# A change to a kernel

A Trainium2 kernel in Tile for eight cores. Each change is traced through the code before it is run; then its result is given, and at the end why.

## The inputs

From the reference program:

~~~python
D_MODEL = 1024
BATCH = 1
SEQ = 2048
DEPTH = 1
D_MIX = D_MODEL
A_HEADS = 4
A_HEAD_DIM = 128
A_WIDTH = A_HEADS * A_HEAD_DIM
CONV_K = 4
CHUNK = 64
B_Q_HEADS = 8
B_KV_HEADS = 2
B_HEAD_DIM = 64
B_GROUP = B_Q_HEADS // B_KV_HEADS
B_WIDTH = B_Q_HEADS * B_HEAD_DIM
B_KV_WIDTH = B_KV_HEADS * B_HEAD_DIM
WINDOW = 128
BLOCK = 128
IN_SIZES = (A_WIDTH, A_WIDTH, A_WIDTH, A_WIDTH, A_HEADS, A_HEADS,
            B_WIDTH, B_KV_WIDTH, B_KV_WIDTH, B_WIDTH)
IN_COLS = sum(IN_SIZES)
DEEPNORM_ALPHA = (2 * DEPTH) ** 0.25
DEEPNORM_BETA = (8 * DEPTH) ** -0.25
LN_EPS = 1e-5
RMS_EPS = 1e-6
L2_EPS = 1e-6
kernel_name = "hybrid_deltanet_swa_sink_alibi_deepnorm"
_drawn_inputs = setup_float32
def setup_float32(seed: int = 0) -> dict:
    key = jax.random.key(0)
    ks = jax.random.split(key, 10)
    x = jax.random.normal(ks[0], (BATCH, SEQ, D_MODEL), jnp.float32)
    col_scale = np.concatenate([
        np.ones(2 * A_WIDTH), np.full(A_WIDTH, DEEPNORM_BETA), np.ones(A_WIDTH + 2 * A_HEADS),
        np.ones(B_WIDTH + B_KV_WIDTH), np.full(B_KV_WIDTH, DEEPNORM_BETA), np.ones(B_WIDTH)]).astype(np.float32)
    w_in = jax.random.normal(ks[1], (DEPTH, D_MODEL, IN_COLS), jnp.float32) * (D_MODEL ** -0.5) * jnp.asarray(col_scale)
    conv_w = jax.random.normal(ks[2], (DEPTH, CONV_K, 3 * A_WIDTH), jnp.float32) * (CONV_K ** -0.5)
    a_log = jnp.log(jax.random.uniform(ks[3], (DEPTH, A_HEADS), jnp.float32, 1.0, 16.0))
    dt = jnp.exp(jax.random.uniform(ks[4], (DEPTH, A_HEADS), jnp.float32, math.log(1e-3), math.log(1e-1)))
    dt_bias = dt + jnp.log(-jnp.expm1(-dt))
    norm_w = 1.0 + 0.02 * jax.random.normal(ks[5], (DEPTH, A_HEAD_DIM), jnp.float32)
    sinks = 0.5 * jax.random.normal(ks[6], (DEPTH, B_Q_HEADS), jnp.float32)
    w_out = jax.random.normal(ks[7], (DEPTH, D_MIX, D_MODEL), jnp.float32) * (D_MIX ** -0.5) * DEEPNORM_BETA
    ln_g = 1.0 + 0.02 * jax.random.normal(ks[8], (DEPTH, D_MODEL), jnp.float32)
    ln_b = 0.02 * jax.random.normal(ks[9], (DEPTH, D_MODEL), jnp.float32)
    return {"x": x, "w_in": w_in, "conv_w": conv_w, "a_log": a_log, "dt_bias": dt_bias,
            "norm_w": norm_w, "sinks": sinks, "w_out": w_out, "ln_g": ln_g, "ln_b": ln_b}
def setup_float32(seed=0):
    import zlib
    import numpy as np
    out = dict(_drawn_inputs(seed))
    spreads = {}
    factors = {'norm_w': 23.83, 'sinks': 36.698, 'ln_g': 8.98, 'ln_b': 8.558}
    for name, (base, spread) in spreads.items():
        noise = np.random.default_rng([zlib.crc32(name.encode()), seed]).standard_normal(out[name].shape)
        drawn = base * np.exp(spread * noise) if base else spread * noise
        out[name] = __import__('jax').numpy.asarray(drawn.astype(out[name].dtype))
    for name, factor in factors.items():
        out[name] = (out[name] * factor).astype(out[name].dtype)
    return out
def setup_inputs():
    return {k: jnp.asarray(v).astype(jnp.bfloat16) for k, v in setup_float32(0).items()}
~~~

## The kernel

This version passes the check below.

~~~python
import contextlib
import numpy as np
import ml_dtypes
import concourse.bass as bass
import concourse.tile as tile
from concourse import mybir
from concourse.libnrt import PhysicalAddress
from concourse.replica_groups import get_dma_mask_from_physical, logical_to_physical_core_id
BF = mybir.dt.bfloat16
F32 = mybir.dt.float32
ACT = mybir.ActivationFunctionType
ALU = mybir.AluOpType
AX = mybir.AxisListType
PS = bass.MemoryType.PSUM
ALPHA = 2.0 ** 0.25
C_Q, C_K, C_V, C_ZA, C_B, C_QB, C_KB, C_VB, C_ZB, C_END = 0, 512, 1024, 1536, 2048, 2056, 2568, 2696, 2824, 3336
def input_shard_spec():
    return {}
def _tables():
    bf = ml_dtypes.bfloat16
    i = np.arange(128)
    lev = np.zeros((128, 5, 32), np.float32)
    s, c = (i % 32)[:, None], np.arange(32)[None, :]
    for n in range(5):
        b = 1 << n
        lev[:, n] = (s // (2 * b) == c // (2 * b)) & ((s // b) % 2 == 0) & ((c // b) % 2 == 1)
    q, k = i[:, None], i[None, :]
    big = -2.0 ** 30
    prev = np.where(k > q, -(q + 128.0 - k), big)
    cur = np.where(k <= q, -(q - k + 0.0), big)
    none = np.full((128, 128), big)
    dist = np.concatenate([np.concatenate([none, cur], 1), np.concatenate([prev, cur], 1)])
    return dict(lev=lev.astype(bf), dist=dist.astype(bf),
                flag=np.concatenate([np.zeros((128, 1)), np.ones((128, 1))]).astype(np.float32))
def kernel(tc, ins, outs):
    nc = tc.nc
    dram = {k: nc.inline_tensor(np.ascontiguousarray(v), name="tbl_" + k) for k, v in _tables().items()}
    x, w_in, conv_w = ins["x"], ins["w_in"], ins["conv_w"]
    out = outs[0]
    pid = nc.partition_id()
    PE, DVE, AC, PL, SP = nc.tensor, nc.vector, nc.scalar, nc.gpsimd, nc.sync
    with contextlib.ExitStack() as st:
        cst = st.enter_context(tc.tile_pool(name="cst", bufs=1))
        wk = st.enter_context(tc.tile_pool(name="wk", bufs=2))
        ps = st.enter_context(tc.tile_pool(name="ps", bufs=2, space=PS))
        pj = st.enter_context(tc.tile_pool(name="pj", bufs=4, space=PS))
        def P(tag, shape, name, dt=F32):
            if tag == "pj":
                return pj.tile(shape, dt, tag=tag, name=name)
            return ps.tile(shape, dt, tag=tag, name=name)
        def C(shape, name, dt=BF):
            return cst.tile(shape, dt, name=name)
        wo = C([128, 8, 1024], "wo")
        big = C([128, 4096], "big")
        AC.preload_act_table_set("natural_log_exp_and_others")
        w_sb = C([128, 8, C_END], "w_sb")
        wv = w_in[0].rearrange("(k p) c -> p k c", p=128)
        def wload(c0, c1):
            SP.dma_start(w_sb[:, :, c0:c1], wv[:, :, c0:c1])
        cw = C([48, 128], "cw")
        AC.dma_start(cw[:], conv_w[0].rearrange("j (t p) -> (j t) p", p=128))
        w_ab = C([128, 8, 8], "w_ab")
        AC.dma_start(w_ab[:], wv[:, :, C_B:C_B + 8])
        wload(C_K, C_K + 256)
        x_nat = C([128, 3, 1024], "x_nat")
        xr = x[0]
        for b in range(2):
            SP.dma_start(x_nat[:, 1 + b, :], xr[bass.ds(pid * 256 + 128 * b, 128), :])
        start = nc.s_assert_within((pid > 0) * (pid * 256 - 128), 0, 1664)
        SP.dma_start(x_nat[:, 0, :], xr[bass.ds(start, 128), :])
        def bcast(src, n, name, eng):
            t = C([128, n], name)
            eng.dma_start(t[:], src.partition_broadcast(128))
            return t
        alog = bcast(ins["a_log"][0], 4, "alog", AC)
        dtb = bcast(ins["dt_bias"][0], 4, "dtb", AC)
        sinks = bcast(ins["sinks"][0], 8, "sinks", AC)
        nw = C([128, 1], "nw")
        AC.dma_start(nw[:], ins["norm_w"][0].rearrange("(p o) -> p o", o=1))
        flag = C([128, 1], "flag", F32)
        SP.dma_start(flag[:], dram["flag"][bass.ds((pid > 0) * 128, 128), :])
        wload(C_K + 256, C_V)
        lev = C([128, 5, 32], "lev")
        SP.dma_start(lev[:], dram["lev"][:])
        for c0 in (C_V, C_V + 256):
            wload(c0, c0 + 256)
        wload(C_KB, C_ZB)
        wload(C_QB, C_KB)
        dist = C([128, 2, 256], "dist")
        SP.dma_start(dist[:, 1], dram["dist"][128:256, :])
        SP.dma_start(dist[:, 0], dram["dist"][bass.ds((pid > 0) * 128, 128), :])
        wload(C_ZB, C_END)
        wload(C_ZA, C_B)
        wload(C_Q, C_Q + 512)
        wov = ins["w_out"][0].rearrange("(t p) d -> p t d", p=128)
        SP.dma_start(wo[:, 4:8], wov[:, 4:8])
        lng = bcast(ins["ln_g"][0], 1024, "lng", SP)
        lnb = bcast(ins["ln_b"][0], 1024, "lnb", SP)
        st.enter_context(tc.manual_schedule(engines={mybir.EngineType.PE, mybir.EngineType.Activation}))
        onesb = C([128, 128], "onesb")
        DVE.memset(onesb[:], 1.0)
        identb = C([128, 128], "identb")
        PL.affine_select(identb[:], onesb[:], [[1, 128]], ALU.is_equal, 0.0, base=0, channel_multiplier=-1)
        utri = C([128, 128], "utri")
        PL.affine_select(utri[:], onesb[:], [[1, 128]], ALU.is_ge, 0.0, base=0, channel_multiplier=-1)
        maskn = C([128, 128], "maskn", F32)
        PL.memset(maskn[:], 0.0)
        PL.affine_select(maskn[:], maskn[:], [[1, 128]], ALU.is_ge, -1e30, base=0, channel_multiplier=-1)
        meanb = C([128, 128], "meanb")
        DVE.memset(meanb[:], 1.0 / 128)
        zerob = C([128, 512], "zerob")
        DVE.memset(zerob[:], 0.0)
        eps = C([128, 3], "eps", F32)
        for j, v in enumerate((1e-6, 1e-5, 5.12e-10)):
            DVE.memset(eps[:, j:j + 1], v)
        Um = C([128, 8, 128], "Um")
        PL.memset(Um[:], 0.0)
        T64 = C([128, 8, 64], "T64")
        PL.memset(T64[:], 0.0)
        Ic = C([128, 32], "Ic")
        for q in range(4):
            qs = slice(32 * q, 32 * q + 32)
            PL.tensor_copy(Ic[qs], identb[qs, qs])
        vbb = C([128, 3, 2, 65], "vbb")
        PL.memset(vbb[:], 1.0)
        swap = C([128, 128], "swap")
        PL.tensor_copy(swap[:, 0:64], identb[:, 64:128])
        PL.tensor_copy(swap[:, 64:128], identb[:, 0:64])
        pwarm = P("pj", [128, 512], "pwarm")
        def warm(n):
            for _ in range(n):
                PE.matmul(pwarm[:], zerob[:, 0:128], zerob[:], start=True, stop=True)
        warm(7)
        pw = P("dn", [128, 48], "pw", BF)
        PE.transpose(pw[:], cw[:], identb[0:48, 0:48])
        cwT = C([128, 48], "cwT")
        DVE.tensor_copy(cwT[:], pw[:])
        diag_kv = wo[:, 0:4].rearrange("p t d -> p (t d)").rearrange("p (t j m) -> p t j m", t=8, j=4)
        diag_q = C([128, 4, 4, 128], "diag_q")
        def diag(t):
            return diag_q[:, t] if t < 4 else diag_kv[:, t - 4]
        cwf = C([128, 48], "cwf", F32)
        DVE.tensor_copy(cwf[:], pw[:])
        for t in (4, 5, 6, 7):
            cv = cwT[:].rearrange("p (j t) -> p t j", j=4)[:, t].unsqueeze(2).to_broadcast([128, 4, 128])
            DVE.tensor_tensor(diag(t), identb[:].unsqueeze(1).to_broadcast([128, 4, 128]), cv, ALU.mult)
        for t in (8, 9, 10, 11, 0, 1, 2, 3):
            for j in range(4):
                PL.tensor_scalar(diag(t)[:, j], identb[:], cwf[:, 12 * j + t:12 * j + t + 1], None, ALU.mult)
        bias = C([128, 2, 2, 2, 2, 256], "bias")
        def build_bias():
            for b in range(2):
                for h in range(8):
                    PL.tensor_scalar(bias[:, b, h // 4, h % 2, (h // 2) % 2], dist[:, b], 2.0 ** (-(h + 1)), None, ALU.mult)
        xT = C([128, 8, 384], "xT")
        for b in (1, 2, 0):
            for hf in range(2):
                pt = P(("dn", "po")[hf], [128, 4, 128], "pxt", BF)
                for k in range(4):
                    if k == 0:
                        warm(2 if b == 1 and hf == 0 else 1)
                    PE.transpose(pt[:, k], x_nat[:, b, 512 * hf + 128 * k:512 * hf + 128 * k + 128], identb[:])
                dst = xT[:, 4 * hf:4 * hf + 4, 128 * b:128 * b + 128]
                if b == 0:
                    if hf:
                        DVE.tensor_scalar(dst, pt[:], flag[:, 0:1], None, ALU.mult)
                    else:
                        AC.activation(dst, pt[:], ACT.Copy, scale=flag[:, 0:1])
                elif hf:
                    DVE.tensor_copy(dst, pt[:])
                else:
                    AC.copy(dst, pt[:])
        nsink = C([128, 8], "nsink", F32)
        nwf = C([128, 1], "nwf", F32)
        qkvT = C([128, 12, 256], "qkvT")
        sq = C([128, 4, 256], "sq")
        pend = []
        def finish(t, acc):
            e = wk.tile([128, 256], F32, name="ez")
            AC.activation(e[:], acc, ACT.Tanh, scale=0.5)
            DVE.scalar_tensor_tensor(qkvT[:, t], e[:], 1.0, acc, ALU.add, ALU.mult)
            if 4 <= t < 8:
                DVE.tensor_tensor(sq[:, t - 4], qkvT[:, t], qkvT[:, t], ALU.mult)
        def conv(t, hT):
            pc = P("pj", [128, 256], "pc")
            for j in range(4):
                PE.matmul(pc[:], diag(t)[:, j], hT[:, j:j + 256], start=j == 0, stop=j == 3)
            finish(t, pc[:])
        def flush():
            while pend:
                conv(*pend.pop(0))
        def proj(t):
            ph = P("pj", [128, 259], "ph")
            for k in range(8):
                PE.matmul(ph[:], w_sb[:, k, 128 * t:128 * t + 128], xT[:, k, 125:384], start=k == 0, stop=k == 7)
            flush()
            hT = wk.tile([128, 260], BF, name="hT")
            (AC.copy if t % 2 else DVE.tensor_copy)(hT[:, 0:259], ph[:])
            pend.append((t, hT))
        kb = C([128, 384], "kb")
        kw = C([128, 384], "kw")
        qb = C([128, 4, 256], "qb")
        gz = C([128, 8, 256], "gz")
        def f_kb():
            pk = P("pj", [128, 384], "pkb")
            for k in range(8):
                PE.matmul(pk[:], w_sb[:, k, C_KB:C_VB], xT[:, k, :], start=k == 0, stop=k == 7)
            flush()
            DVE.tensor_copy(kb[:], pk[:])
        def f_vb():
            pv = P("pj", [128, 3, 128], "pvb")
            for b in range(3):
                for k in range(8):
                    PE.matmul(pv[:, b], xT[:, k, 128 * b:128 * b + 128], w_sb[:, k, C_VB:C_ZB], start=k == 0, stop=k == 7)
            DVE.tensor_scalar(vbb[:, :, :, 0:64], pv[:].rearrange("p b (k d) -> p b k d", k=2), 0.5, None, ALU.mult)
            pk = P("pj", [128, 384], "pkw")
            PE.matmul(pk[:], swap[:], kb[:], start=True, stop=True)
            AC.copy(kw[:], pk[:])
        def f_qb(i):
            pq = P("pj", [128, 256], "pqb")
            for k in range(8):
                PE.matmul(pq[:], w_sb[:, k, C_QB + 128 * i:C_QB + 128 * i + 128], xT[:, k, 128:384], start=k == 0, stop=k == 7)
            AC.activation(qb[:, i], pq[:], ACT.Copy, scale=0.125)
        def f_z(t):
            pz = P("pj", [128, 256], "pzg")
            for k in range(8):
                c0 = C_ZA + 128 * t if t < 4 else C_ZB + 128 * (t - 4)
                PE.matmul(pz[:], w_sb[:, k, c0:c0 + 128], xT[:, k, 128:384], start=k == 0, stop=k == 7)
            flush()
            ez = wk.tile([128, 256], F32, name="ez")
            AC.activation(ez[:], pz[:], ACT.Tanh, scale=0.5)
            DVE.scalar_tensor_tensor(gz[:, t], ez[:], 1.0, pz[:], ALU.add, ALU.mult)
            if t < 4:
                PL.tensor_scalar(gz[:, t], gz[:, t], nwf[:, 0:1], None, ALU.mult)
        yT = C([128, 8, 256], "yT")
        swa = {}
        ytok = C([128, 2, 512], "ytok")
        def f_s(b, kv):
            swa[b, kv] = [wk.tile([128, 4, 256], BF, name="Pn"), wk.tile([128, 4], F32, name="nm"), None]
            Pn, nm, _ = swa[b, kv]
            ss = [P("pj", [128, 2, 256], "s") for _ in range(2)]
            for g in range(2):
                PE.matmul(ss[g][:], identb[:], bias[:, b, kv, g], start=True, stop=False)
            for i2 in range(2):
                for g in range(2):
                    ks = kb if g == kv else kw
                    PE.matmul(ss[g][:, i2], qb[64 * g:64 * g + 64, 2 * kv + i2, 128 * b:128 * b + 128], ks[64 * g:64 * g + 64, 128 * b:128 * b + 256], start=False, stop=i2 == 1)
            for g in range(2):
                j = 2 * g
                mx = wk.tile([128, 2], F32, name="mx")
                DVE.tensor_reduce(mx[:], ss[g][:], AX.X, ALU.max)
                DVE.scalar_tensor_tensor(nm[:, j:j + 2], mx[:], -1.0, nsink[:, 4 * kv + j:4 * kv + j + 2], ALU.mult, ALU.min)
                for i2 in range(2):
                    AC.activation(Pn[:, j + i2], ss[g][:, i2], ACT.Exp, bias=nm[:, j + i2:j + i2 + 1])
        def f_t(b, kv):
            Pn, nm, _ = swa[b, kv]
            pp = P("po" if b == 0 else "pj", [128, 2, 4, 128], "pp", BF)
            for kbk in range(2):
                for j in range(4):
                    PE.transpose(pp[:, kbk, j], Pn[:, j, 128 * kbk:128 * kbk + 128], identb[:])
            PT = wk.tile([128, 2, 4, 128], BF, name="PT")
            AC.copy(PT[:], pp[:])
            swa[b, kv][2] = PT
            DVE.tensor_tensor(nm[:], nm[:], nsink[:, 4 * kv:4 * kv + 4], ALU.subtract)
            AC.activation(nm[:], nm[:], ACT.Exp)
        def f_v(b, kv):
            Pn, nm, PT = swa[b, kv]
            pO = P("po" if b == 0 else "pj", [128, 4, 65], "pO")
            for j in range(4):
                for kbk in range(2):
                    PE.matmul(pO[:, j], PT[:, kbk, j], vbb[:, b + kbk, kv], start=kbk == 0, stop=kbk == 1)
            den = wk.tile([128, 4], F32, name="den")
            DVE.tensor_tensor(den[:], pO[:, :, 64], nm[:], ALU.add)
            DVE.reciprocal(den[:], den[:])
            DVE.tensor_tensor(ytok[:, b, 256 * kv:256 * kv + 256].rearrange("p (i g d) -> p g i d", i=2, g=2), pO[:, :, 0:64].rearrange("p (g i) d -> p g i d", g=2), den[:].rearrange("p (g i) -> p g i", g=2).unsqueeze(3).to_broadcast([128, 2, 2, 64]), ALU.mult)
        def f_y(b):
            py = P("po" if b == 0 else "pj", [128, 4, 128], "pyt", BF)
            for i in range(4):
                PE.transpose(py[:, i], ytok[:, b, 128 * i:128 * i + 128], identb[:])
            DVE.tensor_tensor(yT[:, 4:8, 128 * b:128 * b + 128], py[:], gz[:, 4:8, 128 * b:128 * b + 128], ALU.mult)
        pys = {}
        def f_out(b, n):
            py = P("pj", [128, 512], "pyo")
            for j, t in enumerate((4, 5, 6, 7)):
                PE.matmul(py[:], yT[:, t, 128 * b:128 * b + 128], wo[:, t, 512 * n:512 * n + 512], start=j == 0, stop=False)
            pys[b, n] = py
        def S(b, kv):
            return 1.1, lambda: f_s(b, kv)
        def Z(i):
            return 1.05, lambda: f_z(i)
        def SWA(b, zs):
            zs = list(zs)
            z = lambda n=1: [Z(zs.pop(0)) for _ in range(n) if zs]
            T = lambda kv: [(0.55, lambda: f_t(b, kv))]
            V = lambda kv: [(0.3, lambda: f_v(b, kv))]
            return ([S(b, 0)] + z() + z() + T(0) + [S(b, 1)] + z() + V(0) + z() + T(1) + z() + V(1) + z() + [(0.3, lambda: f_y(b))])
        fills = [(1.5, lambda t=t: proj(t)) for t in (8, 9, 10, 11)]
        fills += [(1.6, f_kb), (1.6, f_vb)] + [(1.05, lambda i=i: f_qb(i)) for i in range(4)]
        fills += SWA(0, (4, 5, 6, 7))
        fills += [(1.5, lambda t=t: proj(t)) for t in (0, 1, 2, 3)]
        fills += SWA(1, (0, 1, 2, 3))
        def F(t=1.0):
            while fills and t > 0:
                c, fn = fills.pop(0)
                fn()
                t -= c
        proj(4)
        pab = P("dn", [128, 2, 8], "pab")
        for c in range(2):
            for k in range(8):
                PE.matmul(pab[:, c], xT[:, k, 128 + 128 * c:256 + 128 * c], w_ab[:, k], start=k == 0, stop=k == 7)
        tt = C([128, 2, 8], "tt", F32)
        DVE.tensor_scalar(tt[:, :, 0:4], pab[:, :, 0:4], -1.0, None, ALU.mult)
        DVE.tensor_tensor(tt[:, :, 4:8], pab[:, :, 4:8], dtb[:].unsqueeze(1).to_broadcast([128, 2, 4]), ALU.add)
        ab = C([128, 2, 8], "ab", F32)
        AC.activation(ab[:], tt[:], ACT.Abs)
        AC.activation(ab[:], ab[:], ACT.Exp, scale=-1.0)
        AC.activation(ab[:], ab[:], ACT.Ln, bias=1.0)
        sp = C([128, 2, 8], "sp", F32)
        DVE.scalar_tensor_tensor(sp[:], tt[:], 0.0, ab[:], ALU.max, ALU.add)
        ea = C([128, 4], "ea", F32)
        AC.activation(ea[:], alog[:], ACT.Exp)
        gg = C([128, 2, 4], "gg", F32)
        DVE.scalar_tensor_tensor(gg[:], sp[:, :, 4:8], -1.0, ea[:].unsqueeze(1).to_broadcast([128, 2, 4]), ALU.mult, ALU.mult)
        g3 = C([128, 2, 8], "g3")
        gr = C([128, 8], "gr", F32)
        ggf = gg[:].rearrange("p c h -> p (c h)")
        DVE.tensor_copy(g3[:, 0], ggf)
        DVE.tensor_tensor(gr[:], ggf, g3[:, 0], ALU.subtract)
        DVE.tensor_copy(g3[:, 1], gr[:])
        proj(5)
        pG = P("dn", [128, 2, 8], "pG")
        for j in range(2):
            PE.matmul(pG[:, 0], utri[:], g3[:, j], start=j == 0, stop=j == 1)
        for j in range(2):
            PE.matmul(pG[:, 1], onesb[:], g3[:, j], start=j == 0, stop=j == 1)
        G = C([128, 2, 8], "G", F32)
        DVE.tensor_copy(G[:], pG[:])
        beta = C([128, 8], "beta", F32)
        AC.activation(beta[:].rearrange("p (c h) -> p c h", c=2), sp[:, :, 0:4], ACT.Exp, scale=-1.0)
        eGl = C([128, 8], "eGl", F32)
        DVE.tensor_tensor(eGl[:], G[:, 1], G[:, 0], ALU.subtract)
        AC.activation(eGl[:], eGl[:], ACT.Exp)
        neG = C([128, 8], "neG", F32)
        AC.activation(neG[:], G[:, 0], ACT.Exp)
        DVE.tensor_scalar(neG[:], neG[:], -1.0, None, ALU.mult)
        gt = C([128, 8], "gt", F32)
        AC.activation(gt[:], G[:, 1], ACT.Exp)
        AC.activation(nsink[:].rearrange("p (k g i) -> p k g i", k=2, g=2), sinks[:].rearrange("p (k i g) -> p k g i", k=2, i=2), ACT.Copy, scale=-1.0)
        AC.activation(nwf[:], nw[:], ACT.Copy, scale=0.5)
        build_bias()
        gI = C([128, 8, 128], "gI")
        for u in range(8):
            PL.tensor_scalar(gI[:, u], identb[:], gt[:, u:u + 1], None, ALU.mult)
        proj(6)
        Gm = big[:, 0:2048].bitcast(F32).rearrange("p (u t) -> p u t", u=8)
        qf = C([128, 8, 128], "qf")
        for hf in range(2):
            pb = P("po", [128, 4, 128], "pb")
            for i in range(4):
                for j in range(2):
                    PE.matmul(pb[:, i], g3[:, j, 4 * hf + i:4 * hf + i + 1].to_broadcast([128, 128]), utri[:], start=j == 0, stop=j == 1)
            us = slice(4 * hf, 4 * hf + 4)
            for i in range(4):
                u = 4 * hf + i
                DVE.scalar_tensor_tensor(Gm[:, u], pb[:, i], G[:, 0, u:u + 1], maskn[:], ALU.subtract, ALU.add)
            AC.activation(qf[:, us], pb[:], ACT.Exp)
        AT = big[:, 2048:3072].rearrange("p (u t) -> p u t", u=8)
        E = big[:, 3072:4096].rearrange("p (u t) -> p u t", u=8)
        proj(7)
        F(0.1)
        for hf in range(2):
            AC.activation(E[:, 4 * hf:4 * hf + 4], Gm[:, 4 * hf:4 * hf + 4], ACT.Exp)
        pss = P("dn", [128, 8], "pss")
        for h in range(4):
            for c in range(2):
                PE.matmul(pss[:, 4 * c + h:4 * c + h + 1], sq[:, h, 128 * c:128 * c + 128], onesb[:, 0:1], start=True, stop=True)
        f = C([128, 8], "f", F32)
        DVE.tensor_scalar(f[:], pss[:], 4e-6, None, ALU.add)
        ss = C([128, 8], "ss", F32)
        DVE.tensor_copy(ss[:], pss[:])
        DVE.reciprocal(f[:], f[:])
        DVE.tensor_tensor(f[:], f[:], beta[:], ALU.mult)
        kds = C([128, 8], "kds", F32)
        DVE.tensor_tensor(kds[:], f[:], eGl[:], ALU.mult)
        for hf in range(2):
            pk = P("po", [128, 4, 128], "pk")
            for h in range(4):
                kk = qkvT[:, 4 + h, 128 * hf:128 * hf + 128]
                PE.matmul(pk[:, h], kk, kk, start=True, stop=True)
            for h in range(4):
                u = 4 * hf + h
                DVE.scalar_tensor_tensor(AT[:, u], pk[:, h], f[:, u:u + 1], E[:, u], ALU.mult, ALU.mult)
        ATd = C([128, 8, 32], "ATd")
        for q in range(4):
            qs = slice(32 * q, 32 * q + 32)
            DVE.tensor_copy(ATd[qs], AT[qs, :, qs])
        L = C([128, 5, 8, 32], "L")
        def mask(n):
            DVE.tensor_tensor(L[:, n], ATd[:], lev[:, n].unsqueeze(1).to_broadcast([128, 8, 32]), ALU.mult)
        mask(0)
        Uc = C([128, 8, 32], "Uc")
        Tc = C([128, 8, 32], "Tc")
        DVE.tensor_tensor(Uc[:], Ic[:].unsqueeze(1).to_broadcast([128, 8, 32]), L[:, 0], ALU.subtract)
        for n in range(1, 5):
            mask(n)
        F(2.9)
        def tiles(fn):
            for u in range(8):
                for q in range(4):
                    fn(u, slice(32 * q, 32 * q + 32))
        pT = P("dn", [128, 8, 32], "pT")
        tiles(lambda u, qs: PE.matmul(pT[qs, u], Uc[qs, u], Ic[qs], start=True, stop=True))
        AC.copy(Tc[:], pT[:])
        kd = C([128, 8, 128], "kd")
        R = C([128, 8, 256], "R")
        def kside(hf):
            pkt = P("po", [128, 4, 128], "pkt", BF)
            us = slice(4 * hf, 4 * hf + 4)
            for h in range(4):
                PE.transpose(pkt[:, h], qkvT[:, 4 + h, 128 * hf:128 * hf + 128], identb[:])
            for h in range(4):
                u = 4 * hf + h
                AC.activation(R[:, u, 128:256], pkt[:, h], ACT.Copy, scale=neG[:, u:u + 1])
            DVE.tensor_tensor(kd[:, us], pkt[:], kds[:, us].unsqueeze(2).to_broadcast([128, 4, 128]), ALU.mult)
        def vside(hf):
            pvt = P("po", [128, 4, 128], "pvt", BF)
            us = slice(4 * hf, 4 * hf + 4)
            for h in range(4):
                PE.transpose(pvt[:, h], qkvT[:, 8 + h, 128 * hf:128 * hf + 128], identb[:])
            DVE.tensor_tensor(R[:, us, 0:128], pvt[:], kn[:, us].unsqueeze(2).to_broadcast([128, 4, 128]), ALU.mult)
        QK = C([128, 8, 128], "QK")
        qdT = C([128, 8, 128], "qdT")
        def qside(hf):
            pq = P("po", [128, 4, 128], "pq")
            us = slice(4 * hf, 4 * hf + 4)
            for h in range(4):
                PE.matmul(pq[:, h], qkvT[:, 4 + h, 128 * hf:128 * hf + 128], qkvT[:, h, 128 * hf:128 * hf + 128], start=True, stop=True)
            for h in range(4):
                u = 4 * hf + h
                DVE.scalar_tensor_tensor(QK[:, u], pq[:, h], f[:, u:u + 1], E[:, u], ALU.mult, ALU.mult)
            DVE.tensor_tensor(qdT[:, us], qkvT[:, 0:4, 128 * hf:128 * hf + 128], qf[:, us], ALU.mult)
        kn = C([128, 8], "kn", F32)
        I32 = mybir.dt.int32
        hs = C([128, 8], "hs", F32)
        yr = C([128, 8], "yr", F32)
        ti = C([128, 8], "ti", F32)
        DVE.tensor_scalar(hs[:], ss[:], 0.25, 1e-6, ALU.mult, ALU.add)
        DVE.tensor_scalar(ti[:].bitcast(I32), hs[:].bitcast(I32), 1, None, ALU.arith_shift_right)
        DVE.tensor_scalar(yr[:].bitcast(I32), ti[:].bitcast(I32), -1, 0x5f3759df, ALU.mult, ALU.add)
        for _ in range(3):
            DVE.tensor_tensor(ti[:], yr[:], yr[:], ALU.mult)
            DVE.tensor_tensor(ti[:], ti[:], hs[:], ALU.mult)
            DVE.tensor_scalar(ti[:], ti[:], -0.5, 1.5, ALU.mult, ALU.add)
            DVE.tensor_tensor(yr[:], yr[:], ti[:], ALU.mult)
        DVE.tensor_tensor(kn[:], yr[:], hs[:], ALU.mult)
        Y = C([128, 8, 32], "Y")
        for n in range(1, 5):
            F(1.1)
            pY = P("dn", [128, 8, 32], "pY")
            tiles(lambda u, qs: PE.matmul(pY[qs, u], L[qs, n, u], Tc[qs, u], start=True, stop=True))
            AC.copy(Y[:], pY[:])
            F(1.1 if n != 2 else 1.2)
            if n == 2:
                kside(0)
                kside(1)
            pZ = P("dn", [128, 8, 32], "pZ")
            pZt = P("dn", [128, 8, 32], "pZt")
            tiles(lambda u, qs: PE.matmul(pZ[qs, u], Uc[qs, u], Y[qs, u], start=True, stop=True))
            tiles(lambda u, qs: PE.matmul(pZt[qs, u], Y[qs, u], Uc[qs, u], start=True, stop=True))
            if n < 4:
                DVE.tensor_tensor(Tc[:], Tc[:], pZ[:], ALU.subtract)
                DVE.tensor_tensor(Uc[:], Uc[:], pZt[:], ALU.subtract)
            else:
                for q in (0, 2):
                    qs = slice(32 * q, 32 * q + 32)
                    DVE.tensor_tensor(T64[qs, :, 0:32], Tc[qs], pZ[qs], ALU.subtract)
                DVE.tensor_tensor(T64[32:64, :, 32:64], Tc[32:64], pZ[32:64], ALU.subtract)
                for q in range(4):
                    qs = slice(32 * q, 32 * q + 32)
                    DVE.tensor_tensor(Um[qs, :, qs], Uc[qs], pZt[qs], ALU.subtract)
            if n == 3:
                vside(0)
            if n == 4:
                vside(1)
        F(1.1)
        pY = P("dn", [128, 8, 32], "pY5")
        for u in range(8):
            for q in (0, 2):
                a, b = slice(32 * q, 32 * q + 32), slice(32 * q + 32, 32 * q + 64)
                PE.matmul(pY[b, u], AT[a, u, b], T64[a, u, 0:32], start=True, stop=True)
        for q in (1, 3):
            qs = slice(32 * q, 32 * q + 32)
            AC.activation(Y[qs], pY[qs], ACT.Copy, scale=-1.0)
        F(1.1)
        pZ = P("dn", [128, 8, 32], "pZ5")
        pZt = P("dn", [128, 8, 32], "pZt5")
        for u in range(8):
            PE.matmul(pZ[32:64, u], Um[32:64, u, 32:64], Y[32:64, u], start=True, stop=True)
        for u in range(8):
            for q in (0, 2):
                a, b = slice(32 * q, 32 * q + 32), slice(32 * q + 32, 32 * q + 64)
                PE.matmul(pZt[a, u], Y[b, u], Um[b, u, b], start=True, stop=True)
        DVE.tensor_copy(T64[32:64, :, 0:32], pZ[32:64])
        for q in (0, 2):
            a = slice(32 * q, 32 * q + 32)
            AC.copy(Um[a, :, 32 * q + 32:32 * q + 64], pZt[a])
        F(1.1)
        Y6 = C([128, 8, 64], "Y6")
        pY = P("dn", [128, 8, 64], "pY6")
        for u in range(8):
            PE.matmul(pY[64:128, u], AT[0:64, u, 64:128], T64[0:64, u], start=True, stop=True)
        AC.activation(Y6[64:128], pY[64:128], ACT.Copy, scale=-1.0)
        F(1.1)
        pZt = P("dn", [128, 8, 64], "pZt6")
        for u in range(8):
            PE.matmul(pZt[0:64, u], Y6[64:128, u], Um[64:128, u, 64:128], start=True, stop=True)
        DVE.tensor_copy(Um[0:64, :, 64:128], pZt[0:64])
        F(1.1)
        SP.dma_start(wo[:, 0:4], wov[:, 0:4])
        uw = C([128, 8, 256], "uw")
        for i in range(4):
            pu = P("dn", [128, 2, 256], "pu")
            for j in range(2):
                PE.matmul(pu[:, j], Um[:, 2 * i + j], R[:, 2 * i + j], start=True, stop=True)
            if i % 2:
                DVE.tensor_copy(uw[:, 2 * i:2 * i + 2], pu[:])
            else:
                AC.copy(uw[:, 2 * i:2 * i + 2], pu[:])
        F()
        B1 = C([128, 4, 128], "B1")
        A1 = C([128, 4, 128], "A1")
        A2T = C([128, 4, 128], "A2T")
        pA = P("dn", [128, 4, 128], "pA")
        for h in range(4):
            PE.matmul(pA[:, h], kd[:, h], uw[:, h, 128:256], start=True, stop=False)
            PE.matmul(pA[:, h], identb[:], gI[:, h], start=False, stop=True)
        AC.copy(A1[:], pA[:])
        pA2 = P("dn", [128, 4, 128], "pA2")
        for h in range(4):
            PE.matmul(pA2[:, h], uw[:, 4 + h, 128:256], kd[:, 4 + h], start=True, stop=False)
            PE.matmul(pA2[:, h], identb[:], gI[:, 4 + h], start=False, stop=True)
        DVE.tensor_copy(A2T[:], pA2[:])
        pB = P("po", [128, 4, 128], "pB")
        for h in range(4):
            PE.matmul(pB[:, h], kd[:, h], uw[:, h, 0:128], start=True, stop=True)
        AC.copy(B1[:], pB[:])
        F()
        mine = C([128, 4, 2, 128], "mine")
        pAs = P("dn", [128, 4, 128], "pAs")
        pBs = P("dn", [128, 4, 128], "pBs")
        for h in range(4):
            PE.matmul(pAs[:, h], A1[:, h], A2T[:, h], start=True, stop=True)
        for h in range(4):
            PE.matmul(pBs[:, h], A2T[:, h], B1[:, h], start=True, stop=False)
            PE.matmul(pBs[:, h], kd[:, 4 + h], uw[:, 4 + h, 0:128], start=False, stop=True)
        AC.copy(mine[:, :, 0], pAs[:])
        DVE.tensor_copy(mine[:, :, 1], pBs[:])
        every = w_sb[:, :, 512:1536]
        with tc.collective(replica_groups=[list(range(8))], shared_outs=[every], sems=1) as cc:
            inc = cc.remote_dma_broadcast_einops(every, mine[:].rearrange("p h e d -> p (h e d)"), remote_sem=cc.sems[0], repeat="R p f -> S p R f")
            cc.wait_inc(cc.sems[0], inc, acquire=[every])
        while len(fills) > 11:
            F(0.1)
        flush()
        qside(0)
        qside(1)
        q2 = C([128, 4, 256], "q2")
        AC.activation(q2[:], qkvT[:, 0:4], ACT.Square, scale=0.128)
        F()
        QpT = C([128, 2, 4, 128], "QpT")
        Q2T = C([128, 4, 128], "Q2T")
        for c in (1, 0):
            pQ = P("dn", [128, 4, 128], "pQ")
            for h in range(4):
                PE.matmul(pQ[:, h], uw[:, 4 * c + h, 128:256], QK[:, 4 * c + h], start=True, stop=True)
            DVE.tensor_tensor(QpT[:, 0] if c == 0 else Q2T[:], pQ[:], qdT[:, 4 * c:4 * c + 4], ALU.add)
        F()
        pQ = P("dn", [128, 4, 128], "pQ3")
        for h in range(4):
            PE.matmul(pQ[:, h], A1[:, h], Q2T[:, h], start=True, stop=True)
        AC.copy(QpT[:, 1], pQ[:])
        po = []
        for c in range(2):
            p = P("po", [128, 4, 128], "poacc")
            PE.matmul(p[:], zerob[:, 0:128], zerob[:], start=True, stop=False)
            for h in range(4):
                PE.matmul(p[:, h], uw[:, 4 * c + h, 0:128], QK[:, 4 * c + h], start=False, stop=False)
                if c:
                    PE.matmul(p[:, h], B1[:, h], Q2T[:, h], start=False, stop=False)
            po.append(p)
        F(2.2)
        S = big[:].rearrange("p (r h d) -> p r h d", r=8, h=4)
        PL.memset(S[:, 0], 0.0)
        ev = every.rearrange("p r (h e d) -> p r h e d", h=4, e=2)
        DVE.tensor_copy(S[:, 1], ev[:, 0, :, 1])
        for r in range(1, 7):
            pa = P("dn", [128, 2, 128], "pSa")
            for h in range(2):
                PE.matmul(pa[:, h], ev[:, r, h, 0], S[:, r, h], start=True, stop=True)
            DVE.tensor_tensor(S[:, r + 1, 0:2], pa[:], ev[:, r, 0:2, 1], ALU.add)
            pb = P("dn", [128, 2, 128], "pSb")
            for h in range(2):
                PE.matmul(pb[:, h], ev[:, r, 2 + h, 0], S[:, r, 2 + h], start=True, stop=False)
                PE.matmul(pb[:, h], identb[:], ev[:, r, 2 + h, 1], start=False, stop=True)
            AC.copy(S[:, r + 1, 2:4], pb[:])
            F(0.5)
        F(99)
        Sin = C([128, 4, 128], "Sin")
        DVE.tensor_copy(Sin[:].rearrange("p h d -> p (h d)").unsqueeze(1), S.rearrange("p r h d -> p r (h d)")[:, bass.ds(pid, 1)])
        f_out(0, 0)
        AC.preload_act_table_set("natural_log_exp_and_others")
        fin = C([128, 2, 1024], "fin")
        pr = {}
        def o_in(b):
            for h in range(4):
                PE.matmul(po[b][:, h], Sin[:, h], QpT[:, b, h], start=False, stop=h == 3)
        def o_sq(b):
            osq = wk.tile([128, 4, 128], BF, name="osq")
            AC.activation(osq[:], po[b][:], ACT.Square)
            og = wk.tile([128, 4, 128], BF, name="og")
            DVE.tensor_tensor(og[:], po[b][:], gz[:, 0:4, 128 * b:128 * b + 128], ALU.mult)
            pr[b] = P("dn", [128, 4, 128], "pr")
            PE.matmul(pr[b][:], meanb[:], q2[:, :, 128 * b:128 * b + 128], start=True, stop=False)
            return osq, og
        def o_rms(b, osq, og):
            PE.matmul(pr[b][:], meanb[:], osq[:], start=False, stop=True)
            lr = wk.tile([128, 4, 128], F32, name="lr")
            AC.activation(lr[:], pr[b][:], ACT.Ln, bias=eps[:, 2:3])
            rs = wk.tile([128, 4, 128], BF, name="rs")
            AC.activation(rs[:], lr[:], ACT.Exp, scale=-0.5)
            DVE.tensor_tensor(yT[:, 0:4, 128 * b:128 * b + 128], og[:], rs[:], ALU.mult)
        rr, ss2 = {}, {}
        def y_mm(b, n):
            for t in range(4):
                PE.matmul(pys[b, n][:], yT[:, t, 128 * b:128 * b + 128], wo[:, t, 512 * n:512 * n + 512], start=False, stop=t == 3)
        def y_sum(b, n):
            ns = slice(512 * n, 512 * n + 512)
            if n == 0:
                rr[b] = wk.tile([128, 1024], F32, name="r")
                ss2[b] = wk.tile([128, 2, 2], F32, name="st2")
            DVE.scalar_tensor_tensor(rr[b][:, ns], x_nat[:, 1 + b, ns], ALPHA, pys[b, n][:], ALU.mult, ALU.add, accum_out=ss2[b][:, 0, n:n + 1])
            junk = wk.tile([128, 512], BF, name="junk")
            AC.activation(junk[:], rr[b][:, ns], ACT.Square, accum_out=ss2[b][:, 1, n:n + 1])
        def y_norm(b):
            mv = wk.tile([128, 2], F32, name="mv")
            DVE.tensor_tensor(mv[:], ss2[b][:, :, 0], ss2[b][:, :, 1], ALU.add)
            nm2 = wk.tile([128, 1], F32, name="nm2")
            DVE.scalar_tensor_tensor(nm2[:], mv[:, 0:1], -1.0 / 1024, mv[:, 0:1], ALU.mult, ALU.mult)
            rstd = wk.tile([128, 1], F32, name="rstd")
            DVE.tensor_scalar(rstd[:], mv[:, 1:2], nm2[:, 0:1], 0.0, ALU.add, ALU.max)
            AC.activation(rstd[:], rstd[:], ACT.Ln, scale=1.0 / 1024, bias=eps[:, 1:2])
            AC.activation(rstd[:], rstd[:], ACT.Exp, scale=-0.5)
            nb = wk.tile([128, 1], F32, name="nb")
            DVE.scalar_tensor_tensor(nb[:], mv[:, 0:1], -1.0 / 1024, rstd[:], ALU.mult, ALU.mult)
            for n in range(2):
                ns = slice(512 * n, 512 * n + 512)
                xn = wk.tile([128, 512], BF, name="xn")
                AC.activation(xn[:], rr[b][:, ns], ACT.Identity, bias=nb[:, 0:1], scale=rstd[:, 0:1])
                DVE.tensor_tensor(xn[:], xn[:], lng[:, ns], ALU.mult)
                DVE.tensor_tensor(fin[:, b, ns], xn[:], lnb[:, ns], ALU.add)
        o_in(0)
        s0 = o_sq(0)
        o_in(1)
        f_out(0, 1)
        o_rms(0, *s0)
        s1 = o_sq(1)
        f_out(1, 0)
        f_out(1, 1)
        y_mm(0, 0)
        y_sum(0, 0)
        y_mm(0, 1)
        y_sum(0, 1)
        o_rms(1, *s1)
        y_mm(1, 0)
        y_mm(1, 1)
        y_norm(0)
        y_sum(1, 0)
        y_sum(1, 1)
        y_norm(1)
        gath = w_sb[:, :, 1288:3336]
        ov = out[0].rearrange("(r b p) d -> b p r d", b=2, p=128)
        with tc.collective(replica_groups=[list(range(8))], shared_outs=[gath], sems=2) as cc:
            for b in range(2):
                bs = slice(1024 * b, 1024 * b + 1024)
                for arm in tc.SwitchCoreId([mybir.EngineType.Pool, mybir.EngineType.SP], n=256):
                    rank = arm.logical % 8
                    cores = [PhysicalAddress.from_phys(logical_to_physical_core_id(arm.logical - rank + r, arm.node_id_4), node_id=arm.node_id_4) for r in range(8)]
                    masks = [get_dma_mask_from_physical(c.phys, cores[0].phys) for c in cores]
                    if rank:
                        cc.remote_dma(gath[:, rank, bs], fin[:, b], remote_sem=cc.sems[b], pid=cores[0].pnc, routing_id=cores[0].rid, dma_engine_mask=masks[rank])
                    else:
                        if b == 0:
                            cc.wait_entry_barrier(synchronizes=[gath])
                        SP.dma_start(ov[b][:, 0], fin[:, b])
                        cc.wait_inc(cc.sems[b], sum(m.bit_count() for m in masks[1:]), acquire=[gath[:, 1:8, bs]])
                        SP.dma_start(ov[b][:, 1:8], gath[:, 1:8, bs])
~~~

## The check

Each version is built for the chip and then run in the instruction-level simulator with its race detector on. The run must end, and the outputs must be finite and agree with the reference within bounds. A version can fail by a data race, a semaphore race, a deadlock, NaN or inf, wrong values, a read of memory that it has not written, or a refusal by the build. The simulator fills memory that was never written with NaN and refuses most reads of bytes that still belong to an earlier tile. Tile gives a tile its slot at its first write; tiles of one tag take their slots in the order in which the code first writes them, while other ready work may be reordered; a deadlock over slots is found when the kernel is built.

## Change 1, to the kernel above

~~~diff
--- before.py
+++ after.py
@@ -85,13 +85,13 @@
         for c0 in (C_V, C_V + 256):
             wload(c0, c0 + 256)
         wload(C_KB, C_ZB)
+        wload(C_Q, C_Q + 512)
         wload(C_QB, C_KB)
         dist = C([128, 2, 256], "dist")
         SP.dma_start(dist[:, 1], dram["dist"][128:256, :])
         SP.dma_start(dist[:, 0], dram["dist"][bass.ds((pid > 0) * 128, 128), :])
         wload(C_ZB, C_END)
         wload(C_ZA, C_B)
-        wload(C_Q, C_Q + 512)
         wov = ins["w_out"][0].rearrange("(t p) d -> p t d", p=128)
         SP.dma_start(wo[:, 4:8], wov[:, 4:8])
         lng = bcast(ins["ln_g"][0], 1024, "lng", SP)
@@ -295,10 +295,13 @@
             V = lambda kv: [(0.3, lambda: f_v(b, kv))]
             return ([S(b, 0)] + z() + z() + T(0) + [S(b, 1)] + z() + V(0) + z() + T(1) + z() + V(1) + z() + [(0.3, lambda: f_y(b))])
         fills = [(1.5, lambda t=t: proj(t)) for t in (8, 9, 10, 11)]
-        fills += [(1.6, f_kb), (1.6, f_vb)] + [(1.05, lambda i=i: f_qb(i)) for i in range(4)]
+        fills += [(1.6, f_kb), (1.6, f_vb)]
+        fills += [(1.5, lambda t=t: proj(t)) for t in (0, 1, 2, 3)]
+        fills += [(1.05, lambda i=i: f_qb(i)) for i in range(4)]
+        fills += [(0.55, lambda: qside(0)), (0.55, lambda: qside(1))]
         fills += SWA(0, (4, 5, 6, 7))
-        fills += [(1.5, lambda t=t: proj(t)) for t in (0, 1, 2, 3)]
-        fills += SWA(1, (0, 1, 2, 3))
+        fills += [Z(0), Z(1), Z(2)]
+        fills += SWA(1, (3,))
         def F(t=1.0):
             while fills and t > 0:
                 c, fn = fills.pop(0)
@@ -439,7 +442,7 @@
             for h in range(4):
                 u = 4 * hf + h
                 DVE.scalar_tensor_tensor(QK[:, u], pq[:, h], f[:, u:u + 1], E[:, u], ALU.mult, ALU.mult)
-            DVE.tensor_tensor(qdT[:, us], qkvT[:, 0:4, 128 * hf:128 * hf + 128], qf[:, us], ALU.mult)
+            PL.tensor_tensor(qdT[:, us], qkvT[:, 0:4, 128 * hf:128 * hf + 128], qf[:, us], ALU.mult)
         kn = C([128, 8], "kn", F32)
         I32 = mybir.dt.int32
         hs = C([128, 8], "hs", F32)
@@ -456,11 +459,11 @@
         DVE.tensor_tensor(kn[:], yr[:], hs[:], ALU.mult)
         Y = C([128, 8, 32], "Y")
         for n in range(1, 5):
-            F(1.1)
+            F(2.1)
             pY = P("dn", [128, 8, 32], "pY")
             tiles(lambda u, qs: PE.matmul(pY[qs, u], L[qs, n, u], Tc[qs, u], start=True, stop=True))
             AC.copy(Y[:], pY[:])
-            F(1.1 if n != 2 else 1.2)
+            F(2.1 if n != 2 else 1.6)
             if n == 2:
                 kside(0)
                 kside(1)
@@ -483,7 +486,7 @@
                 vside(0)
             if n == 4:
                 vside(1)
-        F(1.1)
+        F(2.1)
         pY = P("dn", [128, 8, 32], "pY5")
         for u in range(8):
             for q in (0, 2):
@@ -492,7 +495,7 @@
         for q in (1, 3):
             qs = slice(32 * q, 32 * q + 32)
             AC.activation(Y[qs], pY[qs], ACT.Copy, scale=-1.0)
-        F(1.1)
+        F(2.1)
         pZ = P("dn", [128, 8, 32], "pZ5")
         pZt = P("dn", [128, 8, 32], "pZt5")
         for u in range(8):
@@ -505,19 +508,21 @@
         for q in (0, 2):
             a = slice(32 * q, 32 * q + 32)
             AC.copy(Um[a, :, 32 * q + 32:32 * q + 64], pZt[a])
-        F(1.1)
+        F(2.1)
         Y6 = C([128, 8, 64], "Y6")
         pY = P("dn", [128, 8, 64], "pY6")
         for u in range(8):
             PE.matmul(pY[64:128, u], AT[0:64, u, 64:128], T64[0:64, u], start=True, stop=True)
         AC.activation(Y6[64:128], pY[64:128], ACT.Copy, scale=-1.0)
-        F(1.1)
+        F(2.1)
         pZt = P("dn", [128, 8, 64], "pZt6")
         for u in range(8):
             PE.matmul(pZt[0:64, u], Y6[64:128, u], Um[64:128, u, 64:128], start=True, stop=True)
         DVE.tensor_copy(Um[0:64, :, 64:128], pZt[0:64])
-        F(1.1)
+        F(2.1)
         SP.dma_start(wo[:, 0:4], wov[:, 0:4])
+        while len(fills) > 12:
+            F(0.1)
         uw = C([128, 8, 256], "uw")
         for i in range(4):
             pu = P("dn", [128, 2, 256], "pu")
@@ -560,14 +565,8 @@
         with tc.collective(replica_groups=[list(range(8))], shared_outs=[every], sems=1) as cc:
             inc = cc.remote_dma_broadcast_einops(every, mine[:].rearrange("p h e d -> p (h e d)"), remote_sem=cc.sems[0], repeat="R p f -> S p R f")
             cc.wait_inc(cc.sems[0], inc, acquire=[every])
-        while len(fills) > 11:
-            F(0.1)
-        flush()
-        qside(0)
-        qside(1)
         q2 = C([128, 4, 256], "q2")
         AC.activation(q2[:], qkvT[:, 0:4], ACT.Square, scale=0.128)
-        F()
         QpT = C([128, 2, 4, 128], "QpT")
         Q2T = C([128, 4, 128], "Q2T")
         for c in (1, 0):
@@ -589,7 +588,13 @@
                 if c:
                     PE.matmul(p[:, h], B1[:, h], Q2T[:, h], start=False, stop=False)
             po.append(p)
-        F(2.2)
+        F(99)
+        for b in range(2):
+            for n in range(2):
+                f_out(b, n)
+        def keep_warm(n=1):
+            for _ in range(n):
+                PE.matmul(pys[1, 1][:], zerob[:, 0:128], zerob[:], start=False, stop=False)
         S = big[:].rearrange("p (r h d) -> p r h d", r=8, h=4)
         PL.memset(S[:, 0], 0.0)
         ev = every.rearrange("p r (h e d) -> p r h e d", h=4, e=2)
@@ -604,11 +609,10 @@
                 PE.matmul(pb[:, h], ev[:, r, 2 + h, 0], S[:, r, 2 + h], start=True, stop=False)
                 PE.matmul(pb[:, h], identb[:], ev[:, r, 2 + h, 1], start=False, stop=True)
             AC.copy(S[:, r + 1, 2:4], pb[:])
-            F(0.5)
-        F(99)
+            keep_warm()
+        keep_warm()
         Sin = C([128, 4, 128], "Sin")
         DVE.tensor_copy(Sin[:].rearrange("p h d -> p (h d)").unsqueeze(1), S.rearrange("p r h d -> p r (h d)")[:, bass.ds(pid, 1)])
-        f_out(0, 0)
         AC.preload_act_table_set("natural_log_exp_and_others")
         fin = C([128, 2, 1024], "fin")
         pr = {}
@@ -624,7 +628,6 @@
             PE.matmul(pr[b][:], meanb[:], q2[:, :, 128 * b:128 * b + 128], start=True, stop=False)
             return osq, og
         def o_rms(b, osq, og):
-            PE.matmul(pr[b][:], meanb[:], osq[:], start=False, stop=True)
             lr = wk.tile([128, 4, 128], F32, name="lr")
             AC.activation(lr[:], pr[b][:], ACT.Ln, bias=eps[:, 2:3])
             rs = wk.tile([128, 4, 128], BF, name="rs")
@@ -662,16 +665,17 @@
         o_in(0)
         s0 = o_sq(0)
         o_in(1)
-        f_out(0, 1)
+        s1 = o_sq(1)
+        PE.matmul(pr[0][:], meanb[:], s0[0][:], start=False, stop=True)
+        keep_warm()
+        PE.matmul(pr[1][:], meanb[:], s1[0][:], start=False, stop=True)
+        keep_warm(3)
         o_rms(0, *s0)
-        s1 = o_sq(1)
-        f_out(1, 0)
-        f_out(1, 1)
+        o_rms(1, *s1)
         y_mm(0, 0)
         y_sum(0, 0)
         y_mm(0, 1)
         y_sum(0, 1)
-        o_rms(1, *s1)
         y_mm(1, 0)
         y_mm(1, 1)
         y_norm(0)
~~~

### Trace

1. Hunks in order.
   - Loads: `wload(C_Q, C_Q + 512)` moves earlier on the SP queue. It writes `w_sb` columns 0:512.
   - Fills: `proj(0..3)` now follow `f_vb`, then four `f_qb`, then new `qside(0)`, `qside(1)`, SWA(0), Z(0..2), SWA(1,(3,)). Tags pj, po; buffers `qkvT`, `QK`, `qdT`.
   - `qside`: the `qdT` multiply moves from DVE to Pool.
   - Budgets: several F(1.1) become F(2.1), and one F(1.2) becomes F(1.6). A `while len(fills) > 12` is added before `uw`.
   - Removed: the `> 11` loop, `flush()`, the direct `qside` calls and one `F()`.
   - Tail: `F(99)`, then four `f_out`, and `keep_warm` matmuls into `pys[1, 1]`. F(0.5), the later F(99) and the late `f_out` calls go.
   - `o_rms`: its matmul moves out to the call site, after both `o_sq`.

2. Moved load. Columns 0:512 are read only by `proj(0..3)`, and the tile dependency covers the write. The `every` region is columns 512:1536, so it does not touch these bytes. Harmless.

3. Fill count. The list is 4 proj + 2 (kb, vb) + 4 proj + 4 qb + 2 qside = 16. SWA(0) with four z entries is S, Z4, Z5, T, S, Z6, V, Z7, T, V, y = 11. Then 3 Z, then SWA(1) = S, Z3, T, S, V, T, V, y = 8. The total is 38.

4. Fill consumption.
   - `F(0.1)` after `proj(7)` pops proj 8; `F(2.9)` pops proj 9 and 10.
   - Doubling loop n=1: F(2.1) pops proj 11 and kb; F(2.1) pops vb and proj 0.
   - n=2: F(2.1) pops proj 1 and 2; F(1.6) pops proj 3 and qb 0.
   - n=3: F(2.1) pops qb 1 and qb 2; F(2.1) pops qb 3, qside(0) and qside(1), costing 1.05 + 0.55 + 0.55.
   - n=4: F(2.1) pops S(0,0) and Z4.
   A rounding residue could only shift a boundary; the list order stays.

5. Are the names in `qside` bound when it first runs? `def qside`, `QK` and `qdT` stand before the n loop; `f`, `E` and `qf` are written earlier still. All names exist.

6. Are its data written? `qside` reads `qkvT[:, h, ...]` for h = 0..3. `qkvT[:, t]` is written only in `finish`, called from `conv`, called from `flush`. `proj(t)` calls `flush()` before its own `pend.append((t, hT))`, so a projection's convolution runs only at the next flush.
   - proj(0): `pend` is empty, since f_kb flushed 11; 0 is appended.
   - proj(1) flushes 0, proj(2) flushes 1, proj(3) flushes 2 and appends (3, hT).

7. Does anything flush 3 before `qside(0)`? The calls of `flush()` are in `proj`, `f_kb` and `f_z`; the fourth, in the main body beside the old `qside` calls, is removed. Between proj(3) and qside lie only f_qb(0..3), whose body is eight matmuls and `AC.activation(qb[:, i], pq[:], ACT.Copy, scale=0.125)`, with no flush. The main code run between these pops (pY, Y, kside, pZ, pZt, Tc, Uc) has none either. The next flush is in f_z(4), two fills after qside(1). So `qside(0)` and `qside(1)` precede the only writer of `qkvT[:, 3]`.

8. Can scheduling save it? Dependencies follow the traced order, so the later `finish(3)` is a write after these reads. PE order is also fixed by `manual_schedule`. The read therefore always comes first.

9. What is in those bytes? `qkvT` is one bufs=1 tile of `cst` with its own name, and slices 4..11 and 0..2 have been written, so the tile has its slot. Slice 3 has never been written, and no earlier tile's bytes are shown there. The simulator holds NaN in it. `PE.matmul(pq[:, h], ..., qkvT[:, h, ...])` at h=3 gives NaN in `pq[:, 3]`, then in `QK[:, 3]` and `QK[:, 7]`. The Pool multiply puts NaN into `qdT` for head 3. `poacc` and `QpT` of head 3 carry it, so `yT`, the output projection and every row of `fin` follow.

10. Pool operands. `qkvT`, `qf` and `qdT` are all SBUF; the Trainium skill bars GpSimd from PSUM. Legal.

11. po slots. The `> 12` loop may leave f_y(0), but the `F()` after the uw copies pops it (0.3) with Z0 before `pB`. When the two `poacc` tiles hold both po slots, only b=1 fills remain, and these use pj. There is no slot cycle.

12. pj slots. After F(99), four `pys` tiles take the four slots and no later pj tile is written. `keep_warm` adds zeros with start=False to an open bank written by `f_out(1, 1)`; zero added to a partial sum leaves it unchanged.

13. `pr`: two dn tiles in two slots, each opened by its own q2 matmul and closed by its own osq matmul. Both are allocated after the pSa/pSb uses, so they fit. `q2` reads `qkvT[:, 0:4]` after Z4's flush, so that later read is sound.

14. `wo[:, 0:4]` is reloaded over `diag_kv`. Convolutions 4..11 are flushed by f_kb in n=1, and 0..3 use `diag_q`. Closed.

15. Weighing. The single fault is certain on every schedule: head 3's query slice is consumed before its convolution, because the flush that stood before `qside` is gone and f_qb does not flush. The bytes are unwritten and NaN-filled rather than another tile's, so the forecast is that NaN shows up on the way and reaches the output. Naming it as a read of unwritten memory is the near alternative.

Verdict before the run: it produces NaN or inf (chance of passing: 3 in 100).

### Result

The version read memory that it had not written, or went out of bounds.

~~~text
concourse.bass_interp.WorkerFailure: Worker process crashed during simulation: 1 (exit code 1), 2 (exit code 1), 3 (exit code 1), 4 (exit code 1), 5 (exit code 1), 6 (exit code 1), 7 (exit code 1), 8 (exit code 1)
Worker 1 raised RuntimeError: Attempt to read data for sbuf tensor qkvT_306 (id: 40) accessed memory that's partially uninitialized
(The other workers' errors are in this exception's `raised`, and on stderr.)
~~~

## Trying a fix

Step 7 found it: the refused read of `qkvT_306` is `qside(0)` reading `qkvT[:, 3]` before any flush convolves projection 3. The repair needs a flush between `proj(3)` and `qside(0)`; `f_qb` is the place, since `f_kb` and `f_z` already flush behind their matmuls.

~~~diff
--- before.py
+++ after.py
@@ -221,4 +221,5 @@
             for k in range(8):
                 PE.matmul(pq[:], w_sb[:, k, C_QB + 128 * i:C_QB + 128 * i + 128], xT[:, k, 128:384], start=k == 0, stop=k == 7)
+            flush()
             AC.activation(qb[:, i], pq[:], ACT.Copy, scale=0.125)
         def f_z(t):
~~~

The first `f_qb` now runs convolution 3, whose `finish` writes the missing slice before either `qside`; the other three find `pend` empty. The convolution takes one more pj slot beside `pq`, as in `f_z`, and `hT` was copied earlier. `diag_q` is not touched by the reload of `wo`. The remaining risk is a fault hidden so far in the rearranged tail, with its four held `pys` tiles and the `keep_warm` matmuls, but their slots and accumulation groups appear sound. Chance of passing: 88 in 100.

The patched version passed the check.

The run confirms that the flush in `f_qb` cures the ordering fault and that the rearranged tail passes in the simulator; no chip ran it. No part of the change is given up: only convolution 3 moves ahead of `f_z(4)` in PE order, and the later three `f_qb` calls flush nothing. A `flush()` inside the `qside(0)` fill would serve too; that variant was not tried.

## Why change 1 failed

The deciding rule, every byte written before it is read, is the check's; the order comes from the code. In the passing kernel one call protected projection 3: the `flush()` directly before `qside(0)`. By the budgets, 26 fills are popped before that line, and the last two are `proj(3)` and `f_s(1, 0)`, which does not flush. The change removed that `flush()` and put `qside` ahead of the next call that flushes, `f_z(4)`. A chip would be harmed too: head 3's query would be leftover SBUF bytes (not run).

The trace in hindsight. The cause was right, but the outcome named was not. Steps 6 and 7 decided it.

Step 15 is false: "NaN shows up on the way and reaches the output". The simulator refused the read of `qkvT` itself, so nothing propagated. Step 9's chain of NaN from `pq[:, 3]` through `QK` and `qdT` to `fin` is false for the same reason.

Step 11 is false: "The `> 12` loop may leave f_y(0), but the `F()` after the uw copies pops it (0.3) with Z0". Recounted, 24 fills are gone after the first F(2.1) behind the n loop, and the next pops T, V, f_y(0) and Z0. Two fills remain at the `> 12` loop, so it does nothing, and that `F()` pops f_v(1,1) and f_y(1). "only b=1 fills remain" is therefore false as well: none remain at `poacc`.

The patched version settles the doubts about `keep_warm` and `pr` in the simulator.

To carry over. When a consumer is moved into a queue of deferred work and an explicit `flush()` before it is deleted, check that some call between the last producer and the consumer still flushes that producer's pending entry.
